# Gated block of chunked retention and differential attention, with residual

A Trainium2 kernel in Tile, and a series of changes to it. Each change is traced through the code, then its result is given.

The kernel normalises and transposes x into hT, then multiplies it with column chunks of w_in, each operand split into a high and a low F32R part so that three matmuls form a product. `step` runs one projection and interleaves pieces that `after` queued for the current clock, sorted by key, so attention work of earlier blocks fills the gaps. PE matmuls and transposes land in the PSUM tags "pj", "tr", "s" and "o", which ScalarE and VectorE evacuate, while GpSimd computes on SBUF tiles only. Retention outputs, attention outputs, the differential gates and the merge gates go through DRAM tiles; `d_norm` reloads the differential gates, and the output phase reloads the rest. Dependences recorded from tile accesses in code order, and a fixed slot count per tag, order everything across engines.

## The reference

~~~python
import math
import jax, jax.numpy as jnp
from jax import lax
import numpy as np
D_MODEL = 1024
BATCH = 1
SEQ = 1024
DEPTH = 1
RET_HEADS = 8
RET_DK = 64
RET_DV = 128
RET_CHUNK = 128
DIFF_HEADS = 8
DIFF_DK = 64
DIFF_DV = 2 * DIFF_DK
Q_BLOCK = 128
EPS = 1e-6
RET_QK = RET_HEADS * RET_DK
RET_V = RET_HEADS * RET_DV
DIFF_QK = DIFF_HEADS * 2 * DIFF_DK
DIFF_V = DIFF_HEADS * DIFF_DV
IN_SPLITS = (RET_QK, RET_QK, RET_V, RET_V, DIFF_QK, DIFF_QK, DIFF_V, DIFF_V, D_MODEL, D_MODEL)
N_IN = 2 * RET_QK + 2 * RET_V + 2 * DIFF_QK + 2 * DIFF_V + 2 * D_MODEL
kernel_name = "hybrid_retention_diffattn_gated_block"
def rms_norm(x, g):
    xf = x.astype(jnp.float32)
    xf = xf * lax.rsqrt(jnp.mean(xf * xf, axis=-1, keepdims=True) + EPS)
    return xf * g.astype(jnp.float32)
def retention(q, k, v):
    B, S, H, dk = q.shape
    dv = v.shape[-1]
    C = RET_CHUNK
    n = S // C
    log_gamma = jnp.log1p(-jnp.exp2(-5.0 - jnp.arange(H, dtype=jnp.float32)))
    pos = jnp.arange(C, dtype=jnp.float32)
    rel = pos[:, None] - pos[None, :]
    inner_decay = jnp.where(rel >= 0, jnp.exp(jnp.maximum(rel, 0.0)[None] * log_gamma[:, None, None]), 0.0)
    q_decay = jnp.exp((pos + 1.0)[None] * log_gamma[:, None])
    k_decay = jnp.exp((C - 1.0 - pos)[None] * log_gamma[:, None])
    chunk_decay = jnp.exp(C * log_gamma)
    def to_chunks(t):
        return t.astype(jnp.float32).reshape(B, n, C, H, t.shape[-1]).transpose(1, 0, 3, 2, 4)
    qc = to_chunks(q)
    kc = to_chunks(k) * (dk ** -0.5)
    vc = to_chunks(v)
    def step(state, inp):
        qi, ki, vi = inp
        scores = jnp.einsum('bhnd,bhmd->bhnm', qi, ki) * inner_decay
        out = (jnp.einsum('bhnm,bhme->bhne', scores, vi)
               + jnp.einsum('bhnd,bhde->bhne', qi, state) * q_decay[..., None])
        state = (state * chunk_decay[:, None, None]
                 + jnp.einsum('bhmd,bhme->bhde', ki * k_decay[..., None], vi))
        return state, out
    state0 = jnp.zeros((B, H, dk, dv), jnp.float32)
    _, out = lax.scan(step, state0, (qc, kc, vc))
    return out.transpose(1, 0, 3, 2, 4).reshape(B, S, H, dv)
def diff_attention(q, k, v, lam):
    B, S, H, _, dk = q.shape
    slopes = jnp.exp2(-8.0 * jnp.arange(1, H + 1, dtype=jnp.float32) / H)
    q = q.astype(jnp.float32) * (dk ** -0.5)
    k = k.astype(jnp.float32)
    v = v.astype(jnp.float32)
    outs = []
    for i in range(S // Q_BLOCK):
        start, end = i * Q_BLOCK, (i + 1) * Q_BLOCK
        qb = q[:, start:end]
        kb = k[:, :end]
        vb = v[:, :end]
        dist = (jnp.arange(start, end)[:, None] - jnp.arange(end)[None, :]).astype(jnp.float32)
        s = jnp.einsum('bqhjd,bkhjd->bhjqk', qb, kb) - slopes[None, :, None, None, None] * dist
        s = jnp.where(dist >= 0, s, -jnp.inf)
        p = jax.nn.softmax(s, axis=-1)
        a = p[:, :, 0] - lam * p[:, :, 1]
        outs.append(jnp.einsum('bhqk,bkhe->bqhe', a, vb))
    return jnp.concatenate(outs, axis=1)
def setup_inputs(seed: int = 0) -> dict:
    key = jax.random.key(seed)
    ks = jax.random.split(key, 15)
    f32 = jnp.float32
    n = lambda k, s: jax.random.normal(k, s, f32)
    return {
        "x": n(ks[0], (BATCH, SEQ, D_MODEL)),
        "norm_g": 1.0 + 0.02 * n(ks[1], (DEPTH, D_MODEL)),
        "w_in": n(ks[2], (DEPTH, D_MODEL, N_IN)) * D_MODEL ** -0.5,
        "ret_norm_g": 1.0 + 0.02 * n(ks[3], (DEPTH, RET_V)),
        "ret_w_o": n(ks[4], (DEPTH, RET_V, D_MODEL)) * RET_V ** -0.5,
        "diff_q_norm_g": 1.0 + 0.02 * n(ks[5], (DEPTH, DIFF_DK)),
        "diff_k_norm_g": 1.0 + 0.02 * n(ks[6], (DEPTH, DIFF_DK)),
        "diff_lq1": 0.1 * n(ks[7], (DEPTH, DIFF_DK)),
        "diff_lk1": 0.1 * n(ks[8], (DEPTH, DIFF_DK)),
        "diff_lq2": 0.1 * n(ks[9], (DEPTH, DIFF_DK)),
        "diff_lk2": 0.1 * n(ks[10], (DEPTH, DIFF_DK)),
        "diff_sub_norm_g": 1.0 + 0.02 * n(ks[11], (DEPTH, DIFF_V)),
        "diff_w_o": n(ks[12], (DEPTH, DIFF_V, D_MODEL)) * DIFF_V ** -0.5,
        "w_out": n(ks[13], (DEPTH, D_MODEL, D_MODEL)) * D_MODEL ** -0.5,
    }
def reference(x, norm_g, w_in, ret_norm_g, ret_w_o, diff_q_norm_g, diff_k_norm_g,
              diff_lq1, diff_lk1, diff_lq2, diff_lk2, diff_sub_norm_g, diff_w_o, w_out):
    B, S, _ = x.shape
    split_idx = [int(v) for v in np.cumsum(IN_SPLITS)[:-1]]
    for l in range(DEPTH):
        h = rms_norm(x, norm_g[l]).astype(x.dtype)
        z = jnp.einsum('bsd,dn->bsn', h, w_in[l])
        (q_r, k_r, v_r, gate_r, q_d, k_d, v_d, gate_d,
         mg_r, mg_d) = jnp.split(z, split_idx, axis=-1)
        o_r = retention(q_r.reshape(B, S, RET_HEADS, RET_DK),
                        k_r.reshape(B, S, RET_HEADS, RET_DK),
                        v_r.reshape(B, S, RET_HEADS, RET_DV))
        o_r = rms_norm(o_r, ret_norm_g[l].reshape(RET_HEADS, RET_DV)).reshape(B, S, RET_V)
        o_r = (o_r * jax.nn.silu(gate_r.astype(jnp.float32))).astype(x.dtype)
        y_r = jnp.einsum('bse,ed->bsd', o_r, ret_w_o[l])
        lam_init = 0.8 - 0.6 * math.exp(-0.3 * l)
        lam = (jnp.exp(jnp.sum(diff_lq1[l].astype(jnp.float32) * diff_lk1[l].astype(jnp.float32)))
               - jnp.exp(jnp.sum(diff_lq2[l].astype(jnp.float32) * diff_lk2[l].astype(jnp.float32)))
               + lam_init)
        qd = rms_norm(q_d.reshape(B, S, DIFF_HEADS, 2, DIFF_DK), diff_q_norm_g[l])
        kd = rms_norm(k_d.reshape(B, S, DIFF_HEADS, 2, DIFF_DK), diff_k_norm_g[l])
        o_d = diff_attention(qd, kd, v_d.reshape(B, S, DIFF_HEADS, DIFF_DV), lam)
        o_d = rms_norm(o_d, diff_sub_norm_g[l].reshape(DIFF_HEADS, DIFF_DV)) * (1.0 - lam_init)
        o_d = (o_d.reshape(B, S, DIFF_V) * jax.nn.silu(gate_d.astype(jnp.float32))).astype(x.dtype)
        y_d = jnp.einsum('bse,ed->bsd', o_d, diff_w_o[l])
        m = jax.nn.sigmoid(mg_r) * y_r + jax.nn.sigmoid(mg_d) * y_d
        x = (x + jnp.einsum('bsd,de->bse', m, w_out[l])).astype(x.dtype)
    return x
_drawn_inputs = setup_inputs
def setup_inputs(seed=0):
    import zlib
    import numpy as np
    out = dict(_drawn_inputs(seed))
    spreads = {}
    factors = {'norm_g': 3.278,
     'ret_norm_g': 30.838,
     'diff_q_norm_g': 8.0,
     'diff_k_norm_g': 8.0,
     'diff_lq1': 34.464,
     'diff_lk1': 53.88,
     'diff_lq2': 29.634,
     'diff_lk2': 45.263,
     'diff_sub_norm_g': 36.362}
    for name, (base, spread) in spreads.items():
        noise = np.random.default_rng([zlib.crc32(name.encode()), seed]).standard_normal(out[name].shape)
        drawn = base * np.exp(spread * noise) if base else spread * noise
        out[name] = __import__('jax').numpy.asarray(drawn.astype(out[name].dtype))
    for name, factor in factors.items():
        out[name] = (out[name] * factor).astype(out[name].dtype)
    return out
~~~

## The kernel

This version passes the check below.

~~~python
from contextlib import ExitStack
import numpy as np
import concourse.bass as bass
import concourse.tile as tile
from concourse import mybir
from concourse._compat import with_exitstack
F32 = mybir.dt.float32
F32R = mybir.dt.float32r
AF = mybir.ActivationFunctionType
ALU = mybir.AluOpType
AX = mybir.AxisListType
P = 128
D = 1024
S = 1024
NK = D // P
NT = S // P
H = 8
EPS = 1e-6
Q_R, K_R, V_R, G_R, Q_D, K_D, V_D, G_D, M_R, M_D = (
    0, 512, 1024, 2048, 3072, 4096, 5120, 6144, 7168, 8192)
LAM_INIT = 0.2
BIG = 1e17
SMALL = 2.0 ** -40
FMAX = 3.4028235e38
NWS = 11
NGT = 3
MAN = ()
TLS = True
LAG_S, LAG_PV = 2, 4
K_N = (.1, .25, .4, .55)
D_MIX, K_MIX = 1, .05
K_QK, K_S, L_S, K_PV, L_PV = .7, .1, .8, .3, .8
def shape_constants():
    p = np.arange(P, dtype=np.float64)
    ident = np.eye(P)
    c = np.arange(S)[None, :] - (S - P)
    dist = np.where(c <= p[:, None], c - p[:, None], -3.0e38)
    lg = np.log1p(-np.exp2(-5.0 - np.arange(H)))
    qdec = np.exp((p[:, None] + 1.0) * lg[None])
    kdec = np.exp((P - 1.0 - p[:, None]) * lg[None]) * 0.125
    qk = np.stack([np.concatenate([qdec[:, 4 * g:4 * g + 4], kdec[:, 4 * g:4 * g + 4]], 1)
                   for g in range(2)], 1).reshape(P, 16)
    mask = ((p[None, :] >= p[:, None]).astype(np.float64)[:, None, :]
            * np.exp(-P * lg)[None, :, None]).reshape(P, H * P)
    gc = np.stack([np.where(p < 64, np.exp(P * lg[2 * i]), np.exp(P * lg[2 * i + 1]))
                   for i in range(4)], 1)
    return np.ascontiguousarray(
        np.concatenate([ident, dist, mask, qk, gc], 1).astype(np.float32))
C_ID, C_DIST, C_MASK, C_QK, C_GC, C_END = 0, 128, 1152, 2176, 2192, 2196
@with_exitstack
def tile_hybrid_block(ctx, tc, x, norm_g, w_in, ret_norm_g, ret_w_o, dq_g, dk_g,
                      lq1, lk1, lq2, lk2, sub_g, diff_w_o, w_out, consts, out):
    nc = tc.nc
    if MAN:
        E = mybir.EngineType
        ctx.enter_context(tc.manual_schedule(engines={getattr(E, n) for n in MAN}) if MAN != 'all' else tc.manual_schedule())
    x, w_in, out = x[0], w_in[0], out[0]
    ret_w_o, diff_w_o, w_out = ret_w_o[0], diff_w_o[0], w_out[0]
    const = ctx.enter_context(tc.tile_pool(name="const", bufs=1))
    act = ctx.enter_context(tc.tile_pool(name="act", bufs=16))
    wpool = ctx.enter_context(tc.tile_pool(name="wpool", bufs=NWS))
    dram = ctx.enter_context(tc.tile_pool(name="dram", bufs=1, space=bass.MemoryType.DRAM))
    ps = ctx.enter_context(tc.tile_pool(name="ps", bufs=2, space=bass.MemoryType.PSUM))
    def pst(tag, name, bufs=2):
        return ps.tile([P, 512], F32, tag=tag, name=name, bufs=bufs)
    def split(t, src):
        n = src.shape[-1]
        nc.scalar.activation(t[:, 0, :n], src, AF.Copy)
        nc.vector.tensor_tensor(t[:, 1, :n], src, t[:, 0, :n].bitcast(F32), ALU.subtract)
    def rstd(out_t, ss, pool, name, n, m):
        ms = pool.tile([P, n], F32, tag="rs_ms", name=f"ms_{name}", bufs=2)
        nc.gpsimd.tensor_scalar(ms, ss, m, EPS, ALU.mult, ALU.add)
        nc.gpsimd.tensor_tensor(out_t, ms, mh[:, :n], ALU.pow)
    later = {}
    clock = [0]
    def after(d, w, fn, key=1):
        later.setdefault(clock[0] + d, []).append((w, fn, key))
    def step(o, a, asl, b, bsl):
        items = sorted(later.pop(clock[0], []), key=lambda i: i[2])
        total = sum(i[0] for i in items) or 1.0
        done = 0.0
        for k in range(NK):
            for j, (i0, i1) in enumerate(((0, 0), (0, 1), (1, 0))):
                nc.tensor.matmul(o, a[k][:, i0, asl], b[k][:, i1, bsl],
                                 start=(k == 0 and j == 0), stop=(k == NK - 1 and j == 2))
            while items and (done + 0.5 * items[0][0]) / total <= (k + 1) / NK:
                w, fn, _ = items.pop(0)
                done += w
                fn()
        for _, fn, _ in items:
            fn()
    def tick():
        clock[0] += 1
    def drain():
        while later:
            for _, fn, _ in sorted(later.pop(clock[0], []), key=lambda i: i[2]):
                fn()
            clock[0] += 1
    def wload(name, srcs, n):
        tiles = []
        for k2 in range(NK // 2):
            raw = wpool.tile([P, 2, 512], F32, tag="wraw", name=f"wr_{name}{k2}", bufs=3)
            for src, c0 in srcs:
                w = src.shape[1]
                nc.sync.dma_start(
                    raw[:, :, c0:c0 + w],
                    src[2 * k2 * P:(2 * k2 + 2) * P, :].rearrange("(k p) n -> p k n", p=P))
            for i in range(2):
                w = wpool.tile([P, 2, 512], F32R, tag="w", name=f"w_{name}{k2}{i}")
                split(w, raw[:, i, :n])
                tiles.append(w)
        return tiles
    ident = const.tile([P, P], F32, name="ident")
    nc.sync.dma_start(ident, consts[:, C_ID:C_ID + P])
    g_sb = const.tile([P, NK], F32, name="g_sb")
    nc.gpsimd.dma_start(g_sb, norm_g[0].rearrange("(k p) -> p k", p=P))
    identr = const.tile([P, P], F32R, name="identr")
    nc.vector.tensor_copy(identr, ident)
    mh = const.tile([P, 8], F32, name="mh")
    nc.vector.memset(mh, -0.5)
    qkdec = const.tile([P, 2, 8], F32, name="qkdec")
    nc.gpsimd.dma_start(qkdec, consts[:, C_QK:C_QK + 16].rearrange("p (g c) -> p g c", g=2))
    gcdec = const.tile([P, 4], F32, name="gcdec")
    nc.gpsimd.dma_start(gcdec, consts[:, C_GC:C_GC + 4])
    nlam = const.tile([P, 1], F32, name="nlam")
    gains = const.tile([P, 4, 64], F32, name="gains")
    for i in range(4):
        nc.gpsimd.dma_start(gains[:, i, :], (dq_g if i < 2 else dk_g)[0].partition_broadcast(P))
    ot_r = [dram.tile([P, 4, S], F32, name=f"ot_r{g}") for g in range(2)]
    ot_d = [dram.tile([P, S], F32, name=f"ot_d{h}") for h in range(H)]
    gd = [dram.tile([S, 512], F32, name=f"gd{g}") for g in range(2)]
    mg = [dram.tile([P, S], F32, name=f"mg{i}") for i in range(16)]
    def cols(c, n):
        return w_in[:, c:c + n]
    wspec = {}
    for g in range(2):
        wspec[f"rqk{g}"] = ([(cols(Q_R + 256 * g, 256), 0), (cols(K_R + 256 * g, 256), 256)], 512)
        wspec[f"rv{g}"] = ([(cols(V_R + 512 * g, 512), 0)], 512)
        wspec[f"rg{g}"] = ([(cols(G_R + 512 * g, 512), 0)], 512)
    for g in range(2):
        wspec[f"gd{g}"] = ([(cols(G_D + 512 * g, 512), 0)], 512)
    for h in range(H):
        wspec[f"d{h}"] = ([(cols(Q_D + P * h, P), 0), (cols(K_D + P * h, P), P),
                           (cols(V_D + P * h, P), 2 * P)], 384)
    for c in range(4):
        wspec[f"mg{c}"] = ([(cols(M_R + 512 * c, 512), 0)], 512)
    for br, wsrc in enumerate((ret_w_o, diff_w_o, w_out)):
        for c in range(2):
            wspec[f"o{br}{c}"] = ([(wsrc[:, 512 * c:512 * c + 512], 0)], 512)
    wnames = list(wspec)
    W = {}
    def wnext(name):
        i = wnames.index(name) + 1
        if i < len(wnames):
            W[wnames[i]] = wload(wnames[i], *wspec[wnames[i]])
    hT = {(k, f): act.tile([P, 2, 512], F32R, tag="act", name=f"hT{k}{f}")
          for f in range(2) for k in range(NK)}
    def proj(chunk, t, n=512):
        if t == 3:
            wnext(chunk)
        z = pst("pj", f"z_{chunk}_{t}")
        step(z[:, :n], [hT[k, t // 4] for k in range(NK)], slice((t % 4) * P, (t % 4 + 1) * P),
             W[chunk], slice(0, n))
        return z
    gp = ctx.enter_context(tc.tile_pool(name="gp", bufs=3))
    def gate(z, gain, name):
        gt = gp.tile([P, 512], F32, tag="gt", name=f"gt{name}", bufs=NGT)
        nc.scalar.activation(gt, z, AF.Silu)
        nc.gpsimd.tensor_tensor(gt, gt, gain, ALU.mult)
        return gt
    with tc.tile_pool(name="p0", bufs=2) as p0:
        for t in range(NT):
            xt = p0.tile([P, D], F32, tag="xt", name=f"xt{t}", bufs=3)
            nc.sync.dma_start(xt, x[t * P:(t + 1) * P, :])
            if t == 0:
                W["rqk0"] = wload("rqk0", *wspec["rqk0"])
            sq = p0.tile([P, D], F32, tag="sq", name=f"sq{t}", bufs=1)
            st = p0.tile([P, 2], F32, tag="st", name=f"st{t}")
            nc.scalar.activation(sq, xt, AF.Square, accum_out=st[:, 0:1])
            rstd(st[:, 1:2], st[:, 0:1], p0, f"x{t}", 1, 1.0 / D)
            xn = p0.tile([P, D], F32, tag="xn", name=f"xn{t}")
            nc.vector.tensor_scalar(xn, xt, st[:, 1:2], None, ALU.mult)
            for k4 in range(2):
                tp = pst("tr", f"xT{t}{k4}", 3)
                for j in range(4):
                    k = 4 * k4 + j
                    nc.tensor.transpose(tp[:, j * P:(j + 1) * P], xn[:, k * P:(k + 1) * P], ident)
                for j in range(4):
                    k = 4 * k4 + j
                    dst = hT[k, t // 4]
                    sl = slice((t % 4) * P, (t % 4 + 1) * P)
                    nc.scalar.activation(dst[:, 0, sl], tp[:, j * P:(j + 1) * P], AF.Copy,
                                         scale=g_sb[:, k:k + 1])
                    nc.vector.scalar_tensor_tensor(
                        dst[:, 1, sl], tp[:, j * P:(j + 1) * P], g_sb[:, k:k + 1],
                        dst[:, 0, sl].bitcast(F32), ALU.mult, ALU.subtract)
    with tc.tile_pool(name="rp", bufs=2) as rp:
        mask = rp.tile([P, H, P], F32, name="mask", bufs=1)
        nc.sync.dma_start(mask, consts[:, C_MASK:C_MASK + H * P].rearrange("p (h c) -> p h c", h=H))
        rg = rp.tile([P, S], F32, name="rg", bufs=1)
        nc.gpsimd.dma_start(rg, ret_norm_g[0].partition_broadcast(P))
        qzs = [rp.tile([P, 4, P], F32, name=f"qz{i}", bufs=1) for i in range(3)]
        for qz in qzs:
            nc.gpsimd.memset(qz, 0.0)
        R = {}
        def r_qkT(g, t):
            c = R[g, t]
            tp = pst("tr", f"qkTp{g}{t}", 3)
            for j in range(4):
                nc.tensor.transpose(tp[:, j * P:(j + 1) * P], c["qk"][:, j * P:(j + 1) * P], ident)
            qz = c["qz"] = qzs[t % 3]
            kT = c["kT"] = rp.tile([P, 2, P], F32, tag="kT", name=f"kT{g}{t}")
            for e in range(2):
                b = slice(64 * e, 64 * e + 64)
                nc.scalar.activation(qz[b, e::2, :], tp[b, :256].rearrange("p (a b) -> p a b", b=P),
                                     AF.Copy)
            nc.vector.tensor_copy(kT, tp[:, 256:].rearrange("p (a b) -> p a b", b=P))
        def r_state(g, t):
            c = R[g, t]
            sp = pst("o", f"st{g}{t}", 1).rearrange("p (a b) -> p a b", a=2)
            for a in range(2):
                nc.tensor.matmul(sp[:, a, :], c["qk"][:, 256 + a * P:256 + (a + 1) * P],
                                 c["v"][:, a * 256:(a + 1) * 256], start=True, stop=True)
            ns = c["state"] = rp.tile([P, 2, P], F32, tag="state", name=f"state{g}{t}", bufs=4)
            for e in range(2):
                b = slice(64 * e, 64 * e + 64)
                for a in range(2):
                    if t == 0:
                        nc.vector.tensor_copy(ns[b, a, :], sp[b, a, e * P:(e + 1) * P])
                    else:
                        nc.vector.scalar_tensor_tensor(
                            ns[b, a, :], R[g, t - 1]["state"][b, a, :],
                            gcdec[b, 2 * g + a:2 * g + a + 1],
                            sp[b, a, e * P:(e + 1) * P], ALU.mult, ALU.add)
        def r_score(g, t):
            c = R[g, t]
            sc = pst("s", f"sc{g}{t}")
            for h in range(4):
                nc.tensor.matmul(sc[:, h * P:(h + 1) * P], c["kT"][:, h // 2, :], c["qz"][:, h, :],
                                 start=True, stop=True)
            sT = c["sT"] = rp.tile([P, 4, P], F32, tag="sT", name=f"sT{g}{t}")
            nc.vector.tensor_tensor(sT, sc.rearrange("p (a b) -> p a b", b=P),
                                    mask[:, 4 * g:4 * g + 4, :], ALU.mult)
        def r_o(g, t):
            c = R[g, t]
            o = pst("s", f"ro{g}{t}")
            for h in range(4):
                hsl = slice(h * P, (h + 1) * P)
                nc.tensor.matmul(o[:, hsl], c["sT"][:, h, :], c["v"][:, hsl],
                                 start=True, stop=(t == 0))
                if t > 0:
                    nc.tensor.matmul(o[:, hsl], c["qz"][:, h, :],
                                     R[g, t - 1]["state"][:, h // 2, :], start=False, stop=True)
            sq = rp.tile([P, 4, P], F32, tag="sq", name=f"rsq{g}{t}")
            nc.scalar.activation(sq.rearrange("p a b -> p (a b)"), o, AF.Square)
            ss = rp.tile([P, 8], F32, tag="ss", name=f"rss{g}{t}")
            nc.vector.tensor_reduce(ss[:, :4], sq, AX.X, ALU.add)
            rstd(ss[:, 4:], ss[:, :4], rp, f"r{g}{t}", 4, 1.0 / P)
            o1 = c["o"] = rp.tile([P, 4, P], F32, tag="o1", name=f"ro1{g}{t}")
            nc.vector.tensor_tensor(o1, o.rearrange("p (a b) -> p a b", b=P),
                                    ss[:, 4:].unsqueeze(2).broadcast_to([P, 4, P]), ALU.mult)
            nc.gpsimd.tensor_tensor(o1, o1, c["g"].rearrange("p (a b) -> p a b", b=P), ALU.mult)
        def r_out(g, t):
            o1 = R[g, t]["o"]
            tp = pst("tr", f"roT{g}{t}", 3)
            for h in range(4):
                nc.tensor.transpose(tp[:, h * P:(h + 1) * P], o1[:, h, :], ident)
            oT = rp.tile([P, 4, P], F32, tag="oT", name=f"roTs{g}{t}")
            nc.scalar.activation(oT.rearrange("p a b -> p (a b)"), tp, AF.Copy)
            nc.sync.dma_start(ot_r[g][:, :, t * P:(t + 1) * P], oT)
        for g in range(2):
            for t in range(NT):
                z = proj(f"rqk{g}", t)
                qk = rp.tile([P, 512], F32, tag="qk", name=f"qk{g}{t}", bufs=9)
                nc.vector.tensor_tensor(
                    qk.rearrange("p (a b) -> p a b", b=64), z.rearrange("p (a b) -> p a b", b=64),
                    qkdec[:, g, :].unsqueeze(2).broadcast_to([P, 8, 64]), ALU.mult)
                R[g, t] = dict(qk=qk)
                tick()
            for t in range(NT):
                z = proj(f"rv{g}", t)
                v = R[g, t]["v"] = rp.tile([P, 512], F32, tag="v", name=f"v{g}{t}", bufs=9)
                nc.scalar.activation(v, z, AF.Copy)
                tick()
            for t in range(NT):
                z = proj(f"rg{g}", t)
                R[g, t]["g"] = gate(z, rg[:, 512 * g:512 * g + 512], f"r{g}{t}")
                after(1, .46, lambda a=(g, t): r_qkT(*a))
                if t < NT - 1:
                    after(1, .86, lambda a=(g, t): r_state(*a))
                after(2, .86, lambda a=(g, t): r_score(*a))
                after(3, 1.72, lambda a=(g, t): r_o(*a))
                after(5, .46, lambda a=(g, t): r_out(*a))
                tick()
        sg = {}
        def gd_unit(g, t):
            z = proj(f"gd{g}", t)
            if t == 0:
                sg[g] = gp.tile([P, 512], F32, tag="sg", name=f"sg{g}", bufs=1)
                nc.gpsimd.dma_start(sg[g], sub_g[0, 512 * g:512 * g + 512].partition_broadcast(P))
                nc.gpsimd.tensor_scalar(sg[g], sg[g], 1.0 - LAM_INIT, None, ALU.mult)
            gt = gate(z, sg[g], f"d{g}{t}")
            nc.sync.dma_start(gd[g][t * P:(t + 1) * P, :], gt)
            tick()
        for t in range(NT):
            gd_unit(0, t)
    for t in range(NT):
        gd_unit(1, t)
    with tc.tile_pool(name="dp", bufs=2) as dp:
        ndist = dp.tile([P, S], F32, name="ndist", bufs=1)
        nc.sync.dma_start(ndist, consts[:, C_DIST:C_DIST + S])
        lv = dp.tile([P, 4, 64], F32, tag="gh", name="lv")
        for i, a in enumerate((lq1, lk1, lq2, lk2)):
            nc.gpsimd.dma_start(lv[:, i, :], a[0].partition_broadcast(P))
        ls = dp.tile([P, 4], F32, name="ls", bufs=1)
        lp = dp.tile([P, 4, 64], F32, tag="nsq", name="lp")[:, 0:2, :]
        nc.vector.tensor_tensor(lp, lv[:, 0::2, :], lv[:, 1::2, :], ALU.mult)
        nc.vector.tensor_reduce(ls[:, 0:2], lp, AX.X, ALU.add)
        nc.scalar.activation(ls[:, 2:4], ls[:, 0:2], AF.Exp)
        nc.vector.tensor_tensor(nlam, ls[:, 3:4], ls[:, 2:3], ALU.subtract)
        nc.vector.tensor_scalar(nlam, nlam, -LAM_INIT, None, ALU.add)
        heads = {}
        def dproj(h, t):
            if t == 0:
                gh = dp.tile([P, 4, 64], F32, tag="gh", name=f"gh{h}")
                nc.gpsimd.tensor_copy(gh[:, 2:4, :], gains[:, 2:4, :])
                nc.gpsimd.tensor_scalar(gh[:, 0:2, :], gains[:, 0:2, :], 2.0 ** (h - 2), None, ALU.mult)
                heads[h] = dict(K=[], V=[], Q={}, sp={}, S={}, st={}, aT={}, o={}, O={}, g=gh)
            hd = heads[h]
            z = proj(f"d{h}", t, 384)
            if t % 4 == 0:
                hd["V"].append(dp.tile([P, 4, P], F32, tag="V", name=f"V{h}{t}", bufs=3))
            zqk = z[:, :256].rearrange("p (a b) -> p a b", b=64)
            sq = dp.tile([P, 4, 64], F32, tag="nsq", name=f"nsq{h}{t}")
            nc.scalar.activation(sq, zqk, AF.Square)
            nc.scalar.activation(hd["V"][t // 4][:, t % 4, :], z[:, 256:384], AF.Copy)
            ss = dp.tile([P, 8], F32, tag="nss", name=f"nss{h}{t}")
            sp = hd["sp"][t] = dp.tile([P, 4, 192], F32R, tag="nsp", name=f"nsp{h}{t}")
            def mean():
                nc.vector.tensor_reduce(ss[:, :4], sq, AX.X, ALU.add)
                rstd(ss[:, 4:], ss[:, :4], dp, f"n{h}{t}", 4, 1.0 / 64)
            def scale():
                nc.vector.tensor_tensor(sq, zqk, ss[:, 4:].unsqueeze(2).broadcast_to([P, 4, 64]),
                                        ALU.mult)
                nc.gpsimd.tensor_tensor(sq, sq, hd["g"], ALU.mult)
            def high():
                nc.scalar.activation(sp[:, :, 0:64], sq, AF.Copy)
            def low():
                nc.vector.tensor_tensor(sp[:, :, 64:128], sq, sp[:, :, 0:64].bitcast(F32),
                                        ALU.subtract)
                nc.gpsimd.tensor_copy(sp[:, 0:2, 128:192], sp[:, 0:2, 0:64].bitcast(F32))
            for i, fn in enumerate((mean, scale, high, low)):
                after(1, .01, fn, K_N[i])
        def d_qkT(h, t):
            hd = heads[h]
            sp = hd["sp"].pop(t)
            if t % 4 == 0:
                hd["K"].append(dp.tile([P, 2, 512], F32R, tag="K", name=f"K{h}{t}", bufs=3))
            tq = pst("tr", f"tq{h}{t}", 3).bitcast(F32R)
            tk = pst("tr", f"tk{h}{t}", 3).bitcast(F32R)
            for j in range(2):
                for e in range(2):
                    c = (2 * j + e) * P
                    nc.tensor.transpose(tq[:, c:c + P], sp[:, j, 64 * e:64 * e + P], identr)
                nc.tensor.transpose(tk[:, j * P:(j + 1) * P], sp[:, 2 + j, 0:P], identr)
            Q = dp.tile([P, 2, 2, P], F32R, tag="Q", name=f"Q{h}{t}", bufs=3)
            nc.scalar.activation(Q.rearrange("p a b c -> p (a b c)"), tq.bitcast(F32), AF.Copy)
            nc.vector.tensor_copy(hd["K"][t // 4][:, :, (t % 4) * P:(t % 4 + 1) * P],
                                  tk[:, :256].bitcast(F32).rearrange("p (a b) -> p a b", b=P))
            hd["Q"][t] = Q
        def d_score(h, t, j, f):
            hd = heads[h]
            n = (t + 1) * P
            slope = 2.0 ** -(h + 1)
            m = min(512, n - 512 * f)
            if j == 0 and f == 0:
                hd["st"][t] = dp.tile([P, 8], F32, tag="ast", name=f"ast{h}{t}", bufs=5)
            if f == 0:
                hd["S"][t, j] = dp.tile([P, S], F32, tag=f"S{j}", name=f"S{h}{t}{j}", bufs=3 - j)
            st, sb = hd["st"][t], hd["S"][t, j]
            sp = pst("s", f"sps{h}{t}{j}{f}")
            for e in range(2):
                nc.tensor.matmul(sp[:, :m], hd["Q"][t][:, j, e, :], hd["K"][f][:, j, :m],
                                 start=(e == 0), stop=(e == 1))
            nc.vector.tensor_tensor_reduce(
                sb[:, 512 * f:512 * f + m], sp[:, :m],
                ndist[:, S - n + 512 * f:S - n + 512 * f + m], -slope,
                FMAX if f == 0 else st[:, j:j + 1], ALU.add, ALU.min, st[:, j:j + 1])
            if 512 * f + m < n:
                return
            nc.scalar.activation(sb[:, :n], sb[:, :n], AF.Exp, bias=st[:, j:j + 1], scale=-1.0,
                                 accum_out=st[:, 2 + j:3 + j])
        def d_mix(h, t):
            hd = heads[h]
            n = (t + 1) * P
            st, S0, S1 = hd["st"][t], hd["S"][t, 0], hd["S"].pop((t, 1))
            nc.vector.reciprocal(st[:, 4:6], st[:, 2:4])
            nc.vector.scalar_tensor_tensor(st[:, 6:7], st[:, 2:3], st[:, 5:6], nlam,
                                           ALU.mult, ALU.mult)
            nc.vector.scalar_tensor_tensor(S0[:, :n], S1[:, :n], st[:, 6:7], S0[:, :n],
                                           ALU.mult, ALU.add)
        def d_aT(h, t, f):
            hd = heads[h]
            A = hd["S"][t, 0]
            nb = min(4, t + 1 - 4 * f)
            tp = pst("tr", f"aT{h}{t}{f}", 3)
            for b in range(nb):
                c = 512 * f + b * P
                nc.tensor.transpose(tp[:, b * P:(b + 1) * P], A[:, c:c + P], ident)
            aT = hd["aT"][t, f] = dp.tile([P, 4, P], F32, tag="aT", name=f"aTs{h}{t}{f}", bufs=3)
            (nc.scalar.copy if f == 0 else nc.vector.tensor_copy)(
                aT[:, :nb, :], tp[:, :nb * P].rearrange("p (a b) -> p a b", b=P))
        def d_pv(h, t, f):
            hd = heads[h]
            if f == 0:
                hd["o"][t] = pst("o", f"dops{h}{t}", 1)
            o = hd["o"][t]
            aT = hd["aT"].pop((t, f))
            for b in range(min(4, t + 1 - 4 * f)):
                kb = 4 * f + b
                nc.tensor.matmul(o[:, :P], aT[:, b, :], hd["V"][f][:, b, :],
                                 start=(kb == 0), stop=(kb == t))
            if 4 * f + 4 <= t:
                return
            if t % 4 == 0:
                hd["O"][t // 4] = dp.tile([P, 4, P], F32, tag="O", name=f"O{h}{t}")
            nc.scalar.activation(hd["O"][t // 4][:, t % 4, :], o[:, :P], AF.Copy,
                                 scale=hd["st"][t][:, 4:5])
        def d_norm(h, f, part):
            O = heads[h]["O"][f]
            if part == 0:
                heads[h]["s8"] = dp.tile([P, 6, 4], F32, tag="fs", name=f"fs{h}{f}")
                heads[h]["G"] = dp.tile([P, 4, P], F32, tag="G", name=f"G{h}{f}", bufs=1)
                nc.sync.dma_start(heads[h]["G"], gd[h // 4][f * 512:(f + 1) * 512,
                                                            (h % 4) * P:(h % 4 + 1) * P]
                                  .rearrange("(t p) c -> p t c", p=P))
            s8, G = heads[h]["s8"], heads[h]["G"]
            sc = s8[:, 1, :]
            if part == 0:
                nc.vector.tensor_reduce(s8[:, 0, :], O, AX.X, ALU.max, apply_absolute_value=True)
                nc.vector.tensor_scalar(sc, s8[:, 0, :], BIG, SMALL, ALU.is_le, ALU.max)
                nc.vector.tensor_tensor(O, O, sc.unsqueeze(2).broadcast_to([P, 4, P]), ALU.mult)
                sq = dp.tile([P, 4, P], F32, tag="fsq", name=f"fsq{h}{f}", bufs=1)
                nc.scalar.activation(sq, O, AF.Square)
                nc.vector.tensor_reduce(s8[:, 2, :], sq, AX.X, ALU.add)
            elif part == 1:
                nc.vector.scalar_tensor_tensor(s8[:, 3, :], sc, FMAX, sc, ALU.mult, ALU.mult)
                nc.vector.tensor_tensor(s8[:, 3, :], s8[:, 2, :], s8[:, 3, :], ALU.is_lt)
                rstd(s8[:, 4, :], s8[:, 2, :], dp, f"f{h}{f}", 4, 1.0 / P)
                nc.vector.tensor_tensor(s8[:, 5, :], s8[:, 4, :], s8[:, 3, :], ALU.mult)
            else:
                nc.gpsimd.tensor_tensor(O, O, s8[:, 5, :].unsqueeze(2).broadcast_to([P, 4, P]),
                                        ALU.mult)
                nc.gpsimd.tensor_tensor(O, O, G, ALU.mult)
        def d_out(h, f):
            O = heads[h]["O"].pop(f)
            tp = pst("tr", f"oT{h}{f}", 3)
            for b in range(4):
                nc.tensor.transpose(tp[:, b * P:(b + 1) * P], O[:, b, :], ident)
            oT = dp.tile([P, 512], F32, tag="oT", name=f"doT{h}{f}", bufs=1)
            nc.scalar.activation(oT, tp, AF.Copy)
            nc.sync.dma_start(ot_d[h][:, f * 512:(f + 1) * 512], oT)
        for h in range(H):
            for t in range(NT):
                dproj(h, t)
                nf = (t + 4) // 4
                after(1, .34, lambda a=(h, t): d_qkT(*a), K_QK)
                for j in range(2):
                    for f in range(nf):
                        m = min(512, (t + 1) * P - 512 * f)
                        after(LAG_S, m / 1200, lambda a=(h, t, j, f): d_score(*a),
                              K_S + L_S * (j * nf + f) / (2 * nf))
                after(LAG_S + D_MIX, .01, lambda a=(h, t): d_mix(*a), K_MIX)
                nbs = [min(4, t + 1 - 4 * f) for f in range(nf)]
                seq = [(d_aT, f, .116 * nbs[f]) for f in range(nf)]
                seq += [(d_pv, f, .218 * nbs[f]) for f in range(nf)]
                for i, (fn, f, w) in enumerate(seq):
                    after(LAG_PV, w, lambda fn=fn, a=(h, t, f): fn(*a), K_PV + L_PV * i / len(seq))
                if t % 4 == 3:
                    for i in range(3):
                        after(LAG_PV + 1, .01, lambda a=(h, t // 4, i): d_norm(*a), .1 + .3 * i)
                    after(LAG_PV + 3, .46, lambda a=(h, t // 4): d_out(*a), .9)
                tick()
        for c in range(4):
            for i in range(8):
                f, b = i // 4, i % 4
                if i == 3:
                    wnext(f"mg{c}")
                z = pst("pj", f"z_mg{c}{f}{b}")
                step(z, W[f"mg{c}"], slice(b * P, (b + 1) * P), [hT[k, f] for k in range(NK)],
                     slice(0, 512))
                mt = gp.tile([P, 512], F32, tag="gt", name=f"mt{c}{f}{b}", bufs=NGT)
                nc.scalar.activation(mt, z, AF.Copy)
                nc.sync.dma_start(mg[4 * c + b][:, f * 512:(f + 1) * 512], mt)
                tick()
            if c == 1:
                drain()
    with tc.tile_pool(name="fp", bufs=2) as fp:
        def pair(name, second):
            if second:
                return fp.tile([P, 2, 512], F32R, tag="act2", name=name, bufs=8)
            return act.tile([P, 2, 512], F32R, tag="act", name=name)
        def oload(name, src, f, second):
            r = {}
            for k in range(NK):
                raw = fp.tile([P, 512], F32, tag="oraw", name=f"or_{name}{k}{f}", bufs=3)
                nc.sync.dma_start(raw, src(k)[:, f * 512:(f + 1) * 512])
                r[k, f] = pair(f"o_{name}{k}{f}", second)
                split(r[k, f], raw)
            return r
        def src_r(k):
            return ot_r[k // 4][:, k % 4, :]
        def src_d(k):
            return ot_d[k]
        m, mT = {}, {}
        oT = [{}, {}]
        oT[0].update(oload("r", src_r, 0, True))
        oT[0].update(oload("r", src_r, 1, False))
        for br in range(2):
            for c in range(2):
                for i in range(8):
                    f, b = i // 4, i % 4
                    if i == 3:
                        wnext(f"o{br}{c}")
                    db = 4 * c + b
                    gt = fp.tile([P, 512], F32, tag="mgt", name=f"mgt{br}{db}{f}", bufs=3)
                    nc.sync.dma_start(gt, mg[8 * br + db][:, f * 512:(f + 1) * 512])
                    nc.scalar.activation(gt, gt, AF.Sigmoid)
                    y = pst("pj", f"y{br}{db}{f}")
                    step(y, W[f"o{br}{c}"], slice(b * P, (b + 1) * P),
                         [oT[br][k, f] for k in range(NK)], slice(0, 512))
                    if br == 0:
                        m[db, f] = fp.tile([P, 512], F32, tag="m", name=f"m{db}{f}", bufs=16)
                        nc.vector.tensor_tensor(m[db, f], y, gt, ALU.mult)
                    else:
                        nc.vector.tensor_tensor(gt, y, gt, ALU.mult)
                        nc.vector.tensor_tensor(m[db, f], m[db, f], gt, ALU.add)
                    if br == 0 and c == 1 and i == 1:
                        oT[1].update(oload("d", src_d, 0, False))
                    if br == 0 and c == 1 and i == 5:
                        oT[1].update(oload("d", src_d, 1, True))
                    if br == 1 and c == 1 and b == 3:
                        for k in range(NK):
                            mT[k, f] = pair(f"mT{k}{f}", False)
                            split(mT[k, f], m[k, f])
        for c in range(2):
            for t in range(NT):
                if t == 3:
                    wnext(f"o2{c}")
                xt = fp.tile([P, 512], F32, tag="mgt", name=f"xr{c}{t}", bufs=3)
                nc.sync.dma_start(xt, x[t * P:(t + 1) * P, 512 * c:512 * c + 512])
                y = pst("pj", f"out{c}{t}")
                step(y, [mT[k, t // 4] for k in range(NK)], slice((t % 4) * P, (t % 4 + 1) * P),
                     W[f"o2{c}"], slice(0, 512))
                nc.vector.tensor_tensor(xt, y, xt, ALU.add)
                nc.sync.dma_start(out[t * P:(t + 1) * P, 512 * c:512 * c + 512], xt)
_INS = ["x", "norm_g", "w_in", "ret_norm_g", "ret_w_o", "diff_q_norm_g", "diff_k_norm_g", "diff_lq1",
        "diff_lk1", "diff_lq2", "diff_lk2", "diff_sub_norm_g", "diff_w_o", "w_out"]
_OUTS = [((1, S, D), "float32")]
def kernel(**inputs):
    import concourse.bacc as _bacc
    from concourse.bass_utils import run_bass_kernel_spmd as _run
    nc = _bacc.Bacc("TRN2", target_bir_lowering=False, num_devices=1)
    arrays, args = {}, []
    for name in _INS + ["consts"]:
        a = shape_constants() if name == "consts" else np.ascontiguousarray(inputs[name])
        arrays[f"in_{name}_dram"] = a
        args.append(nc.dram_tensor(f"in_{name}_dram", a.shape, mybir.dt.from_np(a.dtype),
                                   kind="ExternalInput").ap())
    for i, (shape, dtype) in enumerate(_OUTS):
        args.append(nc.dram_tensor(f"out_{i}_dram", shape, mybir.dt.from_np(np.dtype(dtype)),
                                   kind="ExternalOutput").ap())
    with tile.TileContext(nc, schedule_with_timeline_sim=TLS) as tc:
        tile_hybrid_block(tc, *args)
    r = _run(nc, [arrays], core_ids=[0])
    return r.results[0]["out_0_dram"]
~~~

## The check

Each version is built for the chip and then run in the instruction-level simulator with its race detector on. The run must end, and the outputs must be finite and agree with the reference within bounds. A version can fail by a data race (a PSUM bank conflict among them), a semaphore race, a deadlock, NaN or inf, wrong values, a read of memory that it has not written, or a refusal by the build. The simulator fills memory that was never written with NaN and refuses most reads of bytes that still belong to an earlier tile. Tile gives a tile its slot at its first write; tiles of one tag take their slots in the order in which the code first writes them, while other ready work may be reordered; a deadlock over slots is found when the kernel is built.

## Change 1, to the kernel above

~~~diff
--- before.py
+++ after.py
@@ -26,10 +26,10 @@
 NGT = 3
 MAN = ()
 TLS = True
-LAG_S, LAG_PV = 2, 4
+LAG_S, LAG_PV = 2, 3
 K_N = (.1, .25, .4, .55)
 D_MIX, K_MIX = 1, .05
-K_QK, K_S, L_S, K_PV, L_PV = .7, .1, .8, .3, .8
+K_QK, K_S, L_S, K_PV, L_PV = .8, .1, .8, .2, .8
 def shape_constants():
     p = np.arange(P, dtype=np.float64)
     ident = np.eye(P)
~~~

The change lowers LAG_PV from 4 to 3, so d_aT, d_pv, d_norm and d_out run one clock earlier, and moves K_QK to .8 and K_PV to .2. Two things are to be checked: whether d_mix for a block is still issued before the d_aT that now shares its clock, and whether d_qkT at its new key still follows low and precedes the d_score that reads Q and K.

`after(d, w, fn, key)` files a piece under clock + d, and `step` issues each clock's list sorted by key. For a block projected at clock c, every `d_score` piece, with both Exp activations, sits at c+2. `d_mix` sits at `LAG_S + D_MIX`, which is c+3, with key .05. `LAG_PV` = 3 puts `d_aT` and `d_pv` at c+3 too, with keys .2 and .6 for nf = 1, or .2, .4, .6 and .8 for nf = 2. Since .05 is below .2, `d_aT` reads a mixed S0 and `d_pv` a written `st[:, 4:5]`.

At c+1 mean, scale, high and low carry .1, .25, .4 and .55, and `d_qkT` carries .8. It transposes `sp` after `low` has completed it in code order, and its Q and K are read at c+2.

Slots hold as well. S0 has two live tiles of three and "ast" two of five. An O tile first written at clock a is finished by `d_out` at a+6, and the tile that takes over its slot is first written at a+8.

Verdict: it passes the check.

Result: the version passed the check.

## Change 2, to the kernel above

This one passes the check and is taken as given; a later change starts from it.

~~~diff
--- before.py
+++ after.py
@@ -51,9 +51,6 @@
 def tile_hybrid_block(ctx, tc, x, norm_g, w_in, ret_norm_g, ret_w_o, dq_g, dk_g,
                       lq1, lk1, lq2, lk2, sub_g, diff_w_o, w_out, consts, out):
     nc = tc.nc
-    if MAN:
-        E = mybir.EngineType
-        ctx.enter_context(tc.manual_schedule(engines={getattr(E, n) for n in MAN}) if MAN != 'all' else tc.manual_schedule())
     x, w_in, out = x[0], w_in[0], out[0]
     ret_w_o, diff_w_o, w_out = ret_w_o[0], diff_w_o[0], w_out[0]
     const = ctx.enter_context(tc.tile_pool(name="const", bufs=1))
~~~

## Change 3, on top of change 2

~~~diff
--- before.py
+++ after.py
@@ -24,12 +24,8 @@
 FMAX = 3.4028235e38
 NWS = 11
 NGT = 3
-MAN = ()
-TLS = True
-LAG_S, LAG_PV = 2, 4
-K_N = (.1, .25, .4, .55)
-D_MIX, K_MIX = 1, .05
-K_QK, K_S, L_S, K_PV, L_PV = .7, .1, .8, .3, .8
+LAG_S, LAG_PV = 3, 4
+K_QK, K_S, L_S, K_PV, L_PV = .95, 0., .8, .1, .8
 def shape_constants():
     p = np.arange(P, dtype=np.float64)
     ident = np.eye(P)
@@ -332,22 +328,14 @@
             nc.scalar.activation(sq, zqk, AF.Square)
             nc.scalar.activation(hd["V"][t // 4][:, t % 4, :], z[:, 256:384], AF.Copy)
             ss = dp.tile([P, 8], F32, tag="nss", name=f"nss{h}{t}")
+            nc.vector.tensor_reduce(ss[:, :4], sq, AX.X, ALU.add)
+            rstd(ss[:, 4:], ss[:, :4], dp, f"n{h}{t}", 4, 1.0 / 64)
+            nc.vector.tensor_tensor(sq, zqk, ss[:, 4:].unsqueeze(2).broadcast_to([P, 4, 64]), ALU.mult)
+            nc.gpsimd.tensor_tensor(sq, sq, hd["g"], ALU.mult)
             sp = hd["sp"][t] = dp.tile([P, 4, 192], F32R, tag="nsp", name=f"nsp{h}{t}")
-            def mean():
-                nc.vector.tensor_reduce(ss[:, :4], sq, AX.X, ALU.add)
-                rstd(ss[:, 4:], ss[:, :4], dp, f"n{h}{t}", 4, 1.0 / 64)
-            def scale():
-                nc.vector.tensor_tensor(sq, zqk, ss[:, 4:].unsqueeze(2).broadcast_to([P, 4, 64]),
-                                        ALU.mult)
-                nc.gpsimd.tensor_tensor(sq, sq, hd["g"], ALU.mult)
-            def high():
-                nc.scalar.activation(sp[:, :, 0:64], sq, AF.Copy)
-            def low():
-                nc.vector.tensor_tensor(sp[:, :, 64:128], sq, sp[:, :, 0:64].bitcast(F32),
-                                        ALU.subtract)
-                nc.gpsimd.tensor_copy(sp[:, 0:2, 128:192], sp[:, 0:2, 0:64].bitcast(F32))
-            for i, fn in enumerate((mean, scale, high, low)):
-                after(1, .01, fn, K_N[i])
+            nc.scalar.activation(sp[:, :, 0:64], sq, AF.Copy)
+            nc.vector.tensor_tensor(sp[:, :, 64:128], sq, sp[:, :, 0:64].bitcast(F32), ALU.subtract)
+            nc.gpsimd.tensor_copy(sp[:, 0:2, 128:192], sp[:, 0:2, 0:64].bitcast(F32))
         def d_qkT(h, t):
             hd = heads[h]
             sp = hd["sp"].pop(t)
@@ -360,7 +348,7 @@
                     c = (2 * j + e) * P
                     nc.tensor.transpose(tq[:, c:c + P], sp[:, j, 64 * e:64 * e + P], identr)
                 nc.tensor.transpose(tk[:, j * P:(j + 1) * P], sp[:, 2 + j, 0:P], identr)
-            Q = dp.tile([P, 2, 2, P], F32R, tag="Q", name=f"Q{h}{t}", bufs=3)
+            Q = dp.tile([P, 2, 2, P], F32R, tag="Q", name=f"Q{h}{t}", bufs=LAG_S + 1)
             nc.scalar.activation(Q.rearrange("p a b c -> p (a b c)"), tq.bitcast(F32), AF.Copy)
             nc.vector.tensor_copy(hd["K"][t // 4][:, :, (t % 4) * P:(t % 4 + 1) * P],
                                   tk[:, :256].bitcast(F32).rearrange("p (a b) -> p a b", b=P))
@@ -467,7 +455,6 @@
                         m = min(512, (t + 1) * P - 512 * f)
                         after(LAG_S, m / 1200, lambda a=(h, t, j, f): d_score(*a),
                               K_S + L_S * (j * nf + f) / (2 * nf))
-                after(LAG_S + D_MIX, .01, lambda a=(h, t): d_mix(*a), K_MIX)
                 nbs = [min(4, t + 1 - 4 * f) for f in range(nf)]
                 seq = [(d_aT, f, .116 * nbs[f]) for f in range(nf)]
                 seq += [(d_pv, f, .218 * nbs[f]) for f in range(nf)]
@@ -567,7 +554,7 @@
     for i, (shape, dtype) in enumerate(_OUTS):
         args.append(nc.dram_tensor(f"out_{i}_dram", shape, mybir.dt.from_np(np.dtype(dtype)),
                                    kind="ExternalOutput").ap())
-    with tile.TileContext(nc, schedule_with_timeline_sim=TLS) as tc:
+    with tile.TileContext(nc) as tc:
         tile_hybrid_block(tc, *args)
     r = _run(nc, [arrays], core_ids=[0])
     return r.results[0]["out_0_dram"]
~~~

The change removes several scheduling constants and the timeline option, sets LAG_S to 3, inlines the normalisation into dproj, sizes Q by LAG_S + 1 and drops the queued d_mix call. Two things are to be checked: whether each Q tile keeps its slot until its last d_score, and whether st[:, 4:5] and the mixed S0 are written before d_pv and d_aT read them.

`LAG_S` is 3, so tag "Q" has four slots. For a block projected at clock c, `d_qkT` writes Q at c+1 and `d_score` reads it at c+3. The block four later writes its Q at c+5, so each Q keeps its slot past its last reader.

In each "ast" tile, `tensor_tensor_reduce` writes columns 0 and 1, and `accum_out=st[:, 2 + j:3 + j]` writes columns 2 and 3. Columns 4 to 6 are written only inside `d_mix`, and with its `after` line deleted nothing calls that function. At c+4 `d_aT` for head 0, block 0 transposes an S0 that holds the first softmax half alone. That is a second fault, but those bytes are written, so it shows only when outputs are compared.

`d_pv` for the same block follows, and its Copy takes `scale=hd["st"][t][:, 4:5]`. Pool dp opened after p0 and rp had closed and takes over their space, so this unwritten column still belongs to an earlier tile, and the read is refused. A chip would scale by stale bytes.

Verdict: it reads memory that it has not written, or goes out of bounds.

Result: the version read memory that it had not written, or went out of bounds.

~~~text
RuntimeError: Attempt to read data for sbuf tensor ast00_3523 (id: 408) accessed memory that's potentially conflicting with
  - v16_2094 (line 275, id: 248)
~~~

## Change 4, to the kernel above

This one passes the check and is taken as given; a later change starts from it.

~~~diff
--- before.py
+++ after.py
@@ -570,7 +570,7 @@
     for i, (shape, dtype) in enumerate(_OUTS):
         args.append(nc.dram_tensor(f"out_{i}_dram", shape, mybir.dt.from_np(np.dtype(dtype)),
                                    kind="ExternalOutput").ap())
-    with tile.TileContext(nc, schedule_with_timeline_sim=TLS) as tc:
+    with tile.TileContext(nc) as tc:
         tile_hybrid_block(tc, *args)
     r = _run(nc, [arrays], core_ids=[0])
     return r.results[0]["out_0_dram"]
~~~

## Change 5, to the kernel above

~~~diff
--- before.py
+++ after.py
@@ -503,7 +503,7 @@
         def oload(name, src, f, second):
             r = {}
             for k in range(NK):
-                raw = fp.tile([P, 512], F32, tag="oraw", name=f"or_{name}{k}{f}", bufs=3)
+                raw = fp.tile([P, 512], F32, tag="oraw", name=f"or_{name}{k}{f}", bufs=4)
                 nc.sync.dma_start(raw, src(k)[:, f * 512:(f + 1) * 512])
                 r[k, f] = pair(f"o_{name}{k}{f}", second)
                 split(r[k, f], raw)
@@ -523,7 +523,7 @@
                     if i == 3:
                         wnext(f"o{br}{c}")
                     db = 4 * c + b
-                    gt = fp.tile([P, 512], F32, tag="mgt", name=f"mgt{br}{db}{f}", bufs=3)
+                    gt = fp.tile([P, 512], F32, tag="mgt", name=f"mgt{br}{db}{f}", bufs=4)
                     nc.sync.dma_start(gt, mg[8 * br + db][:, f * 512:(f + 1) * 512])
                     nc.scalar.activation(gt, gt, AF.Sigmoid)
                     y = pst("pj", f"y{br}{db}{f}")
~~~

The change raises bufs from 3 to 4 for tag "oraw" in oload and for the gate tiles gt of tag "mgt" in pool fp. Two things are to be checked: whether tag "mgt" is sized consistently when xt still asks for it with bufs=3, and whether fp with the added slots fits in SBUF beside const, act, wpool and gp.

Two lines of pool fp name tag "mgt". In the br, c, i loops `gt` asks for it 2 x 2 x 8 = 32 times, now with `bufs=4`. In the last loop `xt = fp.tile([P, 512], F32, tag="mgt", name=f"xr{c}{t}", bufs=3)` asks for it 16 times with three. A tag is one set of slots in its pool, so all its `tile` calls have to state the same count. The first `xt`, at c = 0 and t = 0, states 3 against the 4 already recorded, and the build stops at that line. Tag "oraw" has one call site, so its 4 is consistent.

The sizes hold a second fault. Per partition fp needs 32 KB for act2, 8 for oraw, 8 for mgt and 32 for m, which is 80 KB. The pools const, act, wpool and gp hold 2.2 + 64 + 56 + 8 = 130.2 KB of the roughly 208 KB usable by the Trainium skill's "SBUF — State Buffer", leaving about 77.8. Slots of a tag are sized to the largest of its tiles, so the size of fp is known only once its calls are traced, and the tag conflict is met first.

Verdict: the build refuses it.

Result: the version was refused by the build.

~~~text
AssertionError: In a pool, same tags must have the same bufs, align_bytes and offset, but bufs 3 != 4 or align_bytes 32 != 32 or offset None != None for mgt
  line 574, in kernel: tile_hybrid_block(tc, *args)
  line 550, in tile_hybrid_block: xt = fp.tile([P, 512], F32, tag="mgt", name=f"xr{c}{t}", bufs=3)
~~~

## Change 6, on top of change 4

~~~diff
--- before.py
+++ after.py
@@ -547,7 +547,7 @@
             for t in range(NT):
                 if t == 3:
                     wnext(f"o2{c}")
-                xt = fp.tile([P, 512], F32, tag="mgt", name=f"xr{c}{t}", bufs=3)
+                xt = fp.tile([P, 512], F32, tag="xr", name=f"xr{c}{t}", bufs=3)
                 nc.sync.dma_start(xt, x[t * P:(t + 1) * P, 512 * c:512 * c + 512])
                 y = pst("pj", f"out{c}{t}")
                 step(y, [mT[k, t // 4] for k in range(NK)], slice((t % 4) * P, (t % 4 + 1) * P),
~~~

The change gives the residual tiles xt of the last loop their own tag "xr" with three slots, where they shared tag "mgt" before. Two things are to be checked: whether each xt slot is reused only after its store to out has finished, and whether fp with act2, oraw, mgt, m and xr fits in SBUF beside const, act, wpool and gp.

Sixteen `xt` tiles go through the three slots of "xr". Each is loaded by a DMA, read and rewritten by `nc.vector.tensor_tensor(xt, y, xt, ALU.add)`, and read by the store to `out`. All three are recorded accesses of the tile, and a slot is released only after every accessor, the store included. The load of a tile three iterations later waits for that release, so reuse is ordered.

Per partition a [P, 512] F32 tile takes 2 KB and a [P, 2, 512] tile 4 KB. Pool fp now holds act2 at 8 x 4 = 32 KB, oraw at 3 x 2 = 6, mgt at 6, m at 16 x 2 = 32, and xr at 6, which is 82 KB.

Beside it stay const with 2.2 KB, act with 16 x 4 = 64, wpool with (3 + 11) x 4 = 56 and gp with (3 + 1) x 2 = 8, together 130.2 KB. The Trainium skill's "SBUF — State Buffer" gives about 208 KB usable, which leaves about 77.8. Pools p0, rp and dp have closed, so nothing more can be gained, and fp cannot be placed.

Verdict: the build refuses it.

Result: the version was refused by the build.

~~~text
ValueError: Not enough space for pool "fp" with 82 kb per partition, max_allocated=0 in MemoryType.SB. There was 77.65625 kb per partition left
  Pool allocated at kernel.py:498
  line 574, in kernel: tile_hybrid_block(tc, *args)
~~~
